# A change to a kernel

A Trainium2 kernel in Tile for eight cores. Each change is traced through the code before it is run; then its result is given, and at the end why.

## The inputs

From the reference program:

~~~python
D_MODEL = 2048
BATCH = 1
SEQ = 256
DEPTH = 1
MIX_WIDTH = D_MODEL
DN_WIDTH = MIX_WIDTH // 2
DN_HEAD_DIM = 128
DN_HEADS = DN_WIDTH // DN_HEAD_DIM
POOL_WIDTH = MIX_WIDTH - DN_WIDTH
POOL_WINDOWS = (2, 4, 8, 16)
POOL_GROUPS = len(POOL_WINDOWS)
POOL_GROUP_DIM = POOL_WIDTH // POOL_GROUPS
SHORT_CONV = 4
CHUNK = 64
D_FF = 5632
FFN_CONV = 3
EPS = 1e-6
IN_WIDTH = 4 * DN_WIDTH + 2 * DN_HEADS + POOL_WIDTH
kernel_name = "hybrid_gdn_pool_convffn"
_drawn_inputs = setup_float32
def setup_float32(seed: int = 0) -> dict:
    key = jax.random.key(0)
    ks = jax.random.split(key, 17)
    nrm = lambda k, shape, s: jax.random.normal(k, shape, dtype=jnp.float32) * s
    L = DEPTH
    dt = jnp.exp(jax.random.uniform(ks[5], (L, DN_HEADS), minval=math.log(1e-3), maxval=math.log(0.1)))
    return {
        "x": nrm(ks[0], (BATCH, SEQ, D_MODEL), 1.0),
        "norm1_w": 1.0 + nrm(ks[1], (L, D_MODEL), 0.02),
        "w_in": nrm(ks[2], (L, D_MODEL, IN_WIDTH), D_MODEL ** -0.5),
        "conv_qkv_w": nrm(ks[3], (L, SHORT_CONV, 3 * DN_WIDTH), SHORT_CONV ** -0.5),
        "a_log": jnp.log(jax.random.uniform(ks[4], (L, DN_HEADS), minval=1.0, maxval=16.0)),
        "dt_bias": dt + jnp.log(-jnp.expm1(-dt)),
        "out_norm_w": 1.0 + nrm(ks[6], (L, DN_HEAD_DIM), 0.02),
        "pool_w": nrm(ks[7], (L, POOL_GROUPS, POOL_GROUP_DIM, POOL_GROUP_DIM), POOL_GROUP_DIM ** -0.5),
        "pool_scale": 1.0 + nrm(ks[8], (L, POOL_WIDTH), 0.02),
        "w_out": nrm(ks[9], (L, MIX_WIDTH, D_MODEL), MIX_WIDTH ** -0.5),
        "norm2_w": 1.0 + nrm(ks[10], (L, D_MODEL), 0.02),
        "w_up": nrm(ks[11], (L, D_MODEL, 2 * D_FF), D_MODEL ** -0.5),
        "conv_ffn_w": nrm(ks[12], (L, FFN_CONV, 2 * D_FF), FFN_CONV ** -0.5),
        "conv_ffn_b": nrm(ks[13], (L, 2 * D_FF), 0.01),
        "w_down": nrm(ks[14], (L, D_FF, D_MODEL), D_FF ** -0.5),
        "final_norm_w": 1.0 + nrm(ks[15], (D_MODEL,), 0.02),
    }
def setup_float32(seed=0):
    import zlib
    import numpy as np
    out = dict(_drawn_inputs(seed))
    spreads = {}
    factors = {'norm1_w': 3.317,
     'out_norm_w': 24.589,
     'pool_scale': 20.493,
     'norm2_w': 13.902,
     'conv_ffn_b': 27.463,
     'final_norm_w': 7.525}
    for name, (base, spread) in spreads.items():
        noise = np.random.default_rng([zlib.crc32(name.encode()), seed]).standard_normal(out[name].shape)
        drawn = base * np.exp(spread * noise) if base else spread * noise
        out[name] = __import__('jax').numpy.asarray(drawn.astype(out[name].dtype))
    for name, factor in factors.items():
        out[name] = (out[name] * factor).astype(out[name].dtype)
    return out
def setup_inputs():
    return {k: jnp.asarray(v).astype(jnp.bfloat16) for k, v in setup_float32(0).items()}
~~~

## The kernel

This version passes the check below.

~~~python
from contextlib import ExitStack
import ml_dtypes
import numpy as np
import concourse.bass as bass
from concourse import mybir
BF = mybir.dt.bfloat16
F32 = mybir.dt.float32
I32 = mybir.dt.int32
AF = mybir.ActivationFunctionType
OP = mybir.AluOpType
MUL, ADD, SUB = OP.mult, OP.add, OP.subtract
GRP = [list(range(8))]
EPS = 1e-6
NEG = -1e30
def input_shard_spec():
    return {}
def _consts():
    i = np.arange(128)
    b8, b32 = ((i[:, None] // n == i[None, :] // n).astype(np.float32) for n in (8, 32))
    bf = np.concatenate([b8, b32 - b8, 1.0 - b32], axis=1).astype(ml_dtypes.bfloat16)
    t = np.arange(256)
    pw = np.zeros((8, 128, 2, 128), np.float32)
    for gi, w in enumerate((2, 4, 8, 16)):
        d = t[None, :] - t[:, None]
        m = ((d >= 0) & (d < w)) / np.minimum(t[None, :] + 1, w) - (d == 0)
        for half in range(2):
            win = m[112 * half:112 * half + 144, 128 * half:128 * half + 128]
            pw[2 * gi + half, :, 0] = win[0:128]
            pw[2 * gi + half, 0:16, 1] = win[128:144]
    return bf, pw.astype(ml_dtypes.bfloat16)
def kernel(tc, ins, outs):
    nc = tc.nc
    out = outs[0]
    cb_np, pw_np = _consts()
    cb_d = nc.inline_tensor(cb_np, name="cbf")
    pw_d = nc.inline_tensor(pw_np, name="poolmat")
    ds = bass.ds
    ET = mybir.EngineType
    es = ExitStack()
    sb = es.enter_context(tc.sbuf_pool(name="sb", bufs=1))
    wk = es.enter_context(tc.sbuf_pool(name="wk", bufs=2))
    fw = es.enter_context(tc.sbuf_pool(name="fw", bufs=3))
    front = tc.sbuf_pool(name="front", bufs=1)
    fr = front.__enter__()
    pa = es.enter_context(tc.psum_pool(name="pa", bufs=2))
    pg = es.enter_context(tc.psum_pool(name="pg", bufs=6))
    order = tc.manual_schedule(engines={ET.PE, ET.Activation, ET.DVE, ET.Pool})
    def acc(shape, dt=F32):
        return pa.tile(shape, dt, name="acc", tag="acc")
    def gps(shape, dt=F32):
        return pg.tile(shape, dt, name="gps", tag="gps")
    def hold(dma, after):
        tc.add_manual_dep(dma.ins, after.ins.name,
                          mybir.DependencyInfo(mybir.DependencyClass.Sync, mybir.DependencyReason.DATA), reason="DMA turn")
    HS = [slice(0, 128), slice(128, 256)]
    R2 = range(2)
    mm, dve, act, pool = nc.tensor.matmul, nc.vector, nc.scalar, nc.gpsimd
    x, w_in = ins["x"], ins["w_in"]
    wr = w_in[0].rearrange("(k p) c -> p k c", p=128)
    idb = sb.tile([128, 128], BF, name="idb")
    nrm1 = fr.tile([16, 128], BF, name="nrm1")
    taps = fr.tile([12, 128], BF, name="taps")
    pool.memset(idb[:], 0.0)
    pool.affine_select(out=idb[:], in_=idb[:], compare_op=OP.not_equal, fill=1.0, base=0, pattern=[[-1, 128]], channel_multiplier=1)
    negs = fr.tile([128, 2, 128], BF, name="negs")
    upf = fr.tile([128, 2, 128], F32, name="upf")
    neg_t, neg_s = negs[:, 0, :], negs[:, 1, :]
    act.dma_start(out=nrm1[:], in_=ins["norm1_w"][0].rearrange("(k p) -> k p", p=128))
    x_sb = fr.tile([128, 2, 2048], BF, name="x_sb")
    for h, n in ((0, 512), (1, 1024)):
        for c in range(0, 2048, n):
            nc.sync.dma_start(out=x_sb[:, h, c:c + n], in_=x[0, HS[h], c:c + n])
    pid = nc.sync.partition_id()
    gpid = pool.partition_id()
    vpid = dve.partition_id()
    tpid = nc.tensor.partition_id()
    grp = pid // 2
    adt = fr.tile([128, 2], BF, name="adt")
    pool.dma_start(out=adt[:, 0:1], in_=ins["a_log"][0:1, ds(gpid, 1)].to_broadcast([128, 1]))
    pool.dma_start(out=adt[:, 1:2], in_=ins["dt_bias"][0:1, ds(gpid, 1)].to_broadcast([128, 1]))
    cw = ins["conv_qkv_w"][0].rearrange("j (t c) -> t j c", t=3)
    for t in (1, 0, 2):
        pool.dma_start(out=taps[4 * t:4 * t + 4, :], in_=cw[t, :, ds(gpid * 128, 128)])
    prmB = fr.tile([128, 128], BF, name="prmB")
    pool.memset(prmB[:], 0.0)
    pool.memset(negs[:], 0.0)
    pool.memset(upf[:, 0, :], 1.0)
    pool.memset(upf[:, 1, :], -1.0)
    pool.affine_select(out=neg_t, in_=neg_t, compare_op=OP.is_ge, fill=NEG, base=0, pattern=[[1, 128]], channel_multiplier=-1)
    pool.affine_select(out=neg_s, in_=neg_s, compare_op=OP.is_gt, fill=NEG, base=0, pattern=[[-1, 128]], channel_multiplier=1)
    for i in R2:
        pool.affine_select(out=upf[:, i, :], in_=upf[:, i, :], compare_op=OP.is_ge, fill=0.0, base=0, pattern=[[1, 128]], channel_multiplier=-1)
    fcw, fcb = ins["conv_ffn_w"][0], ins["conv_ffn_b"]
    tiny = [(prmB[0:2, :], ins["norm2_w"][0, ds(pid * 256, 256)].rearrange("(k p) -> k p", p=128)),
            (prmB[2:4, :], ins["pool_scale"][0, ds(grp * 256, 256)].rearrange("(k p) -> k p", p=128))]
    for gi in R2:
        tiny += [(prmB[4 + 15 * gi:19 + 15 * gi, :], fcw[:, ds(pid * 704 + 5632 * gi, 640)].rearrange("j (r c) -> j r c", c=128)),
                 (prmB[34:37, 64 * gi:64 * gi + 64], fcw[:, ds(pid * 704 + 5632 * gi + 640, 64)]),
                 (prmB[37 + 5 * gi:42 + 5 * gi, :], fcb[0, ds(pid * 704 + 5632 * gi, 640)].rearrange("(r c) -> r c", c=128)),
                 (prmB[47:48, 64 * gi:64 * gi + 64], fcb[0:1, ds(pid * 704 + 5632 * gi + 640, 64)])]
    def load_tiny():
        if tiny:
            o_, i_ = tiny.pop(0)
            nc.sync.dma_start(out=o_, in_=i_)
    w_ba = fr.tile([128, 16, 16], BF, name="w_ba")
    nc.sync.dma_start(out=w_ba[:, :, :], in_=wr[:, :, 4096:4112])
    w_all = fr.tile([128, 4, 16, 128], BF, name="w_all")
    for kk in range(4):
        nc.sync.dma_start(out=w_all[:, 1, 4 * kk:4 * kk + 4, :], in_=wr[:, 4 * kk:4 * kk + 4, ds(1024 + pid * 128, 128)])
    cb = fr.tile([128, 3 * 128], BF, name="cb")
    nc.sync.dma_start(out=cb[:], in_=cb_d[:, :])
    def load_w(t):
        for kk in range(2):
            nc.sync.dma_start(out=w_all[:, t, 8 * kk:8 * kk + 8, :], in_=wr[:, 8 * kk:8 * kk + 8, ds(1024 * t + pid * 128, 128)])
            load_tiny()
    load_w(0)
    load_w(2)
    w_u = fr.tile([128, 16, 256], BF, name="w_u")
    for kk in range(2):
        nc.sync.dma_start(out=w_u[:, 8 * kk:8 * kk + 8, :], in_=wr[:, 8 * kk:8 * kk + 8, ds(4112 + grp * 256, 256)])
        load_tiny()
    pmat = fr.tile([128, 2, 128], BF, name="pmat")
    nc.sync.dma_start(out=pmat[:], in_=pw_d[ds(pid, 1)].rearrange("g p a t -> (g p) a t"))
    w_p = fr.tile([128, 2, 256], BF, name="w_p")
    nc.sync.dma_start(out=w_p[:], in_=ins["pool_w"][0, ds(grp, 1)].rearrange("g (a p) d -> p (g a) d", p=128))
    load_w(3)
    while tiny:
        load_tiny()
    onw = fr.tile([128, 128], BF, name="onw")
    nc.sync.dma_start(out=onw[:], in_=ins["out_norm_w"][0:1, :].to_broadcast([128, 128]))
    xs = fr.tile([128, 2, 256], BF, name="xs")
    nc.sync.dma_start(out=xs[:], in_=x[0, :, ds(pid * 256, 256)].rearrange("(h p) c -> p h c", p=128))
    w_o = fr.tile([128, 16, 256], BF, name="w_o")
    for kk in (1, 0):
        nc.sync.dma_start(out=w_o[:, 8 * kk:8 * kk + 8, :],
                          in_=ins["w_out"][0, 1024 * kk:1024 * kk + 1024, ds(pid * 256, 256)].rearrange("(k p) c -> p k c", p=128))
    wu = sb.tile([128, 16, 1408], BF, name="wu")
    wur = ins["w_up"][0].rearrange("(k p) c -> p k c", p=128)
    wu_dma = []
    for lo, n in ((0, 256), (256, 256), (512, 192)):
        for gi in R2:
            for kk in range(4):
                wu_dma.append(nc.sync.dma_start(out=wu[:, 4 * kk:4 * kk + 4, 704 * gi + lo:704 * gi + lo + n],
                                                in_=wur[:, 4 * kk:4 * kk + 4, ds(5632 * gi + pid * 704 + lo, n)]))
    wd = sb.tile([128, 8, 5, 256], BF, name="wd")
    wdr = ins["w_down"][0]
    wd_dma = []
    for s in range(5):
        for a in R2:
            wd_dma.append(nc.sync.dma_start(
                out=wd[:, 4 * a:4 * a + 4, s, :],
                in_=wdr.rearrange("(r f) c -> f r c", r=8)[128 * s:128 * s + 128, 4 * a:4 * a + 4, ds(pid * 256, 256)]))
    wd5 = sb.tile([128, 4, 256], BF, name="wd5")
    for r in range(8):
        nc.sync.dma_start(out=wd5[16 * r:16 * r + 16, :, :],
                          in_=wdr[704 * r + 640:704 * r + 704, ds(pid * 256, 256)].rearrange("(j p) c -> p j c", p=16))
    fnw = sb.tile([128, 256], BF, name="fnw")
    nc.sync.dma_start(out=fnw[:], in_=ins["final_norm_w"][ds(pid * 256, 256)].unsqueeze(0).to_broadcast([128, 256]))
    cst = sb.tile([128, 8], F32, name="cst")
    onec, mhalf = cst[:, 0:1], cst[:, 1:2]
    mhalf2, ebase2, epsc = cst[:, 5:7], cst[:, 3:5], cst[:, 7:8]
    phalf2 = sb.tile([128, 2], F32, name="phalf2")
    epsrow = sb.tile([1, 128], F32, name="epsrow")
    onesb = sb.tile([128, 128], BF, name="onesb")
    onesf = sb.tile([128, 128], F32, name="onesf")
    dummy = sb.tile([128, 1], F32, name="dummy")
    idf = sb.tile([128, 128], F32, name="idf")
    lvl = [cb[:, 128 * i:128 * i + 128] for i in range(3)]
    pc = fr.tile([128, 28], F32, name="pc")
    n1c = pc[:, 0:16]
    diag = fr.tile([128, 8, 128], BF, name="diag")
    eh2 = [sb.tile([128, 16, 128], BF, name=f"eh2{h}") for h in R2]
    ess = [sb.tile([8, 128], F32, name=f"ess{h}") for h in R2]
    ead = [fr.tile([128, 8, 128], BF, name=f"ead{h}") for h in R2]
    eap = fr.tile([128, 8, 256], BF, name="eap")
    ss1 = fr.tile([128, 2], F32, name="ss1")
    rstd1 = fr.tile([128, 2], F32, name="rstd1")
    xT = fr.tile([128, 16, 256], BF, name="xT")
    r1bc = fr.tile([128, 256], F32, name="r1bc")
    cols = sb.tile([128, 12, 2], F32, name="cols")
    _b, g, t0, _t, gc, ngc, ktl, egc, t1, rb, bl, e0 = (cols[:, i, :] for i in range(12))
    adf = fr.tile([128, 2], F32, name="adf")
    raw = fr.tile([128, 3, 260], BF, name="raw")
    s2 = fr.tile([128, 3, 256], BF, name="s2")
    sq_, sk_, sv_ = (s2[:, t, :] for t in range(3))
    ssq = fr.tile([128, 2, 2], F32, name="ssq")
    D = [fr.tile([128, 128], F32, name=f"D{h}") for h in R2]
    DT = [fr.tile([128, 128], F32, name=f"DT{h}") for h in R2]
    cvq = fr.tile([128, 256], F32, name="cvq")
    egrow = fr.tile([128, 128], F32, name="egrow")
    gb = [fr.tile([128, 128], F32, name=f"gb{h}") for h in R2]
    pcb = sb.tile([128, 48], F32, name="pcb")
    dve.memset(onec, 1.0)
    dve.memset(cst[:, 1:2], -0.5)
    dve.memset(cst[:, 3:5], float(np.e))
    dve.memset(cst[:, 5:7], -0.5)
    dve.memset(onesf[:], 1.0)
    dve.memset(epsc, EPS)
    dve.memset(phalf2[:], 0.5)
    dve.memset(epsrow[:], 4 * EPS)
    dve.memset(onesb[:], 1.0)
    dve.memset(raw[:, :, 0:3], 0.0)
    order.__enter__()
    act.activation(dummy[:], onec, AF.Ln)
    pp = gps([128, 16], BF)
    nc.tensor.transpose(pp[:], nrm1[:], idb[0:16, 0:16])
    dve.tensor_copy(n1c, pp[:])
    dve.tensor_copy(idf[:], idb[:])
    def transpose_x(h, kk):
        pt = (gps if kk % 2 else acc)([128, 4, 128], BF)
        for k in range(4):
            nc.tensor.transpose(pt[:, k, :], x_sb[:, h, (kk * 4 + k) * 128:(kk * 4 + k + 1) * 128], idb[:])
        dve.tensor_tensor(out=xT[:, kk * 4:kk * 4 + 4, HS[h]], in0=pt[:],
                          in1=n1c[:, kk * 4:kk * 4 + 4].unsqueeze(2).to_broadcast([128, 4, 128]), op=MUL)
    def square_x(h):
        act.activation(eh2[h][:].rearrange("p k t -> p (k t)"), x_sb[:, h, :], AF.Square, accum_out=ss1[:, h:h + 1])
    def warm(n):
        p = gps([128, 128])
        for i in range(n):
            mm(p[:], idb[:], idb[:], start=(i == 0), stop=(i == n - 1))
    def mk_diag(i, t):
        for j in range(4):
            c = 16 + 4 * t + j
            if t == 1:
                act.activation(diag[:, i + j, :], idb[:], AF.Copy, scale=pc[:, c:c + 1])
            else:
                pool.tensor_scalar(diag[:, i + j, :], idb[:], pc[:, c:c + 1], 0.0, op0=MUL, op1=ADD)
    pbs = []
    def logits(h):
        pb = gps([128, 2, 8])
        for k in range(16):
            mm(pb[:].rearrange("p t h -> p (t h)"), xT[:, k, HS[h]], w_ba[:, k, :], start=(k == 0), stop=(k == 15))
        pbs.append(pb)
    square_x(0)
    square_x(1)
    for h in R2:
        for kk in range(4):
            transpose_x(h, kk)
            if (h, kk) == (1, 2):
                dve.tensor_scalar(ss1[:], ss1[:], 1.0 / 2048, EPS, op0=MUL, op1=ADD)
        if h == 0:
            warm(2)
    pool.tensor_tensor(out=rstd1[:], in0=ss1[:], in1=mhalf2, op=OP.pow)
    pt_ = gps([128, 12], BF)
    nc.tensor.transpose(pt_[:], taps[:], idb[0:12, 0:12])
    logits(0)
    logits(1)
    pk = [acc([128, 128]) for _ in R2]
    def proj_k(h, lo, hi):
        for k in range(lo, hi):
            mm(pk[h][:], w_all[:, 1, k, :], xT[:, k, HS[h]], start=(k == 0), stop=(k == 15))
    dve.tensor_copy(pc[:, 16:28], pt_[:])
    mk_diag(0, 1)
    dve.tensor_copy(adf[:], adt[:])
    for h in R2:
        dve.tensor_scalar(t1[:, h:h + 1], pbs[h][:, 1, ds(vpid, 1)], rstd1[:, h:h + 1], adf[:, 1:2], op0=MUL, op1=ADD)
    dve.scalar_tensor_tensor(t0, t1, -1.0, t1, op0=MUL, op1=OP.min)
    pool.tensor_tensor(out=e0, in0=ebase2, in1=t0, op=OP.pow)
    pool.tensor_tensor(out=adf[:, 0:1], in0=cst[:, 3:4], in1=adf[:, 0:1], op=OP.pow)
    mk_diag(4, 2)
    dgs = []
    for h in R2:
        dg = wk.tile([128, 128], F32, name="dg")
        dve.tensor_scalar(dg[:], idf[:], rstd1[:, h:h + 1], None, op0=MUL)
        dgs.append(dg)
    for h in R2:
        dve.tensor_scalar(bl[:, h:h + 1], pbs[h][:, 0, ds(vpid, 1)], rstd1[:, h:h + 1], None, op0=MUL)
    nbeta = cols[:, 3, :]
    proj_k(0, 0, 8)
    rps = gps([128, 256])
    for h in R2:
        mm(rps[:, HS[h]], onesf[:], dgs[h][:], start=True, stop=True)
    act.activation(g, e0, AF.Ln, bias=onec)
    dve.tensor_copy(r1bc[:], rps[:])
    proj_k(0, 8, 16)
    proj_k(1, 0, 6)
    act.activation(t0, bl, AF.Tanh, scale=0.5)
    dve.scalar_tensor_tensor(g, t1, 0.0, g, op0=OP.max, op1=ADD)
    dve.tensor_scalar(g, g, adf[:, 0:1], -1.0, op0=MUL, op1=MUL)
    dve.tensor_tensor(out=raw[:, 1, 3:131], in0=pk[0][:], in1=r1bc[:, HS[0]], op=MUL)
    dve.tensor_scalar(gb[0][:], onesf[:], g[:, 0:1], None, op0=MUL)
    dve.tensor_scalar(nbeta, t0, 1.0, -0.5, op0=ADD, op1=MUL)
    pgc_ = []
    def cumsum():
        pgc = gps([128, 2, 2])
        mm(pgc[:, 0, :], upf[:, 0, :], g, start=True, stop=True)
        mm(pgc[:, 1, :], onesf[:], g, start=True, stop=True)
        def post():
            dve.tensor_copy(gc, pgc[:, 0, :])
            dve.tensor_scalar(ngc, pgc[:, 0, :], -1.0, None, op0=MUL)
            dve.tensor_tensor(out=ktl, in0=pgc[:, 1, :], in1=gc, op=SUB)
            act.activation(egc, gc, AF.Exp)
            act.activation(ktl, ktl, AF.Exp)
        return post
    def decay(h):
        p = gps([128, 128])
        mm(p[:], gb[h][:], upf[:, 1, :], start=True, stop=False)
        mm(p[:], upf[:, 0, :], gb[h][:], start=False, stop=False)
        mm(p[:], idb[:], neg_s, start=False, stop=True)
        act.activation(D[h][:], p[:], AF.Exp)
    def decay_t(h):
        p = gps([128, 128])
        mm(p[:], gb[h][:], upf[:, 0, :], start=True, stop=True)
        def post():
            if h == 1:
                act.activation(egrow[:], p[:], AF.Exp)
            dve.tensor_tensor(out=DT[h][:], in0=p[:], in1=neg_t, op=ADD)
            return lambda: act.activation(DT[h][:], DT[h][:], AF.Exp, bias=ngc[:, h:h + 1])
        return post
    def conv_k(h, p):
        for j in range(4):
            mm(p, diag[:, j, :], raw[:, 1, 128 * h + j:128 * h + j + 128], start=(j == 0), stop=(j == 3))
    def conv_q():
        c = cvq
        pool.tensor_scalar(c[:], raw[:, 0, 0:256], pc[:, 16:17], 0.0, op0=MUL, op1=ADD)
        for j in range(1, 4):
            tp = wk.tile([128, 256], F32, name="tapq")
            pool.tensor_scalar(tp[:], raw[:, 0, j:j + 256], pc[:, 16 + j:17 + j], 0.0, op0=MUL, op1=ADD)
            pool.tensor_tensor(out=c[:], in0=c[:], in1=tp[:], op=ADD)
    def conv_v():
        cur["cv"] = acc([128, 256])
        for j in range(4):
            mm(cur["cv"][:], diag[:, 4 + j, :], raw[:, 2, j:j + 256], start=(j == 0), stop=(j == 3))
    def silu2(t, sl, p):
        n = sl.stop - sl.start
        th = wk.tile([128, 256], F32, name="th")
        act.activation(th[:, 0:n], p, AF.Tanh, scale=0.5)
        dve.scalar_tensor_tensor(s2[:, t, sl], th[:, 0:n], 1.0, p, op0=ADD, op1=MUL)
    def sumsq_q():
        sq = wk.tile([128, 256], BF, name="sq")
        dve.tensor_tensor(out=sq[:], in0=s2[:, 0, :], in1=s2[:, 0, :], op=MUL)
        def post():
            pss = gps([128, 2])
            for h in R2:
                mm(pss[:, h:h + 1], sq[:, HS[h]], onesb[:, 0:1], start=True, stop=True)
            return lambda: dve.tensor_scalar(epsq[:], pss[:], 4 * EPS, 128 * EPS, op0=ADD, op1=MUL)
        return post
    def w_(nm, h, dt=BF):
        return wk.tile([128, 128], dt, name=nm, tag=f"{nm}{h}")
    TT = [None, None]
    rk = fr.tile([128, 2], F32, name="rk")
    def inverse(h):
        pq = gps([128, 128])
        conv_k(h, pq[:])
        silu2(1, HS[h], pq[:])
        if h == 0:
            decay(0)
        yield 1
        p = gps([128, 128])
        mm(p[:], sk_[:, HS[h]], sk_[:, HS[h]], start=True, stop=True)
        sq = wk.tile([128, 128], BF, name="sqk")
        dve.tensor_tensor(out=sq[:], in0=sk_[:, HS[h]], in1=sk_[:, HS[h]], op=MUL)
        pss = gps([128, 1])
        mm(pss[:], epsrow[:], onesf[0:1, 0:1], start=True, stop=False)
        mm(pss[:], sq[:], onesb[:, 0:1], start=False, stop=True)
        dve.tensor_scalar(D[h][:], D[h][:], nbeta[:, h:h + 1], None, op0=MUL)
        dve.reciprocal(rk[:, h:h + 1], pss[:])
        M = w_("M", h)
        dve.scalar_tensor_tensor(M[:], p[:], rk[:, h:h + 1], D[h][:], op0=MUL, op1=MUL)
        yield 1
        p = gps([128, 128], BF)
        nc.tensor.transpose(p[:], M[:], idb[:])
        P, PT, T = w_("P", h), w_("PT", h), w_("T", h)
        dve.tensor_tensor(out=P[:], in0=M[:], in1=lvl[0], op=MUL)
        dve.tensor_tensor(out=PT[:], in0=p[:], in1=lvl[0], op=MUL)
        dve.tensor_tensor(out=T[:], in0=P[:], in1=idb[:], op=ADD)
        Mo = [None] * 3
        for i in (1, 2):
            Mo[i] = fr.tile([128, 128], BF, name=f"Mo{h}{i}")
            pool.tensor_tensor(out=Mo[i][:], in0=M[:], in1=lvl[i], op=MUL)
        yield 1
        pA, pB = gps([128, 128]), gps([128, 128])
        mm(pB[:], P[:], PT[:], start=True, stop=True)
        mm(pA[:], PT[:], P[:], start=True, stop=True)
        P2, P2T, Q2T = w_("P2", h), w_("P2T", h), w_("Q2T", h)
        act.copy(P2T[:], pB[:])
        dve.tensor_tensor(out=Q2T[:], in0=pB[:], in1=idb[:], op=ADD)
        act.copy(P2[:], pA[:])
        yield 1
        pA, pB = gps([128, 128]), gps([128, 128])
        mm(pA[:], Q2T[:], T[:], start=True, stop=True)
        mm(pB[:], P2[:], P2T[:], start=True, stop=True)
        T2, Q4T = w_("T2", h), w_("Q4T", h)
        act.copy(T2[:], pA[:])
        dve.tensor_tensor(out=Q4T[:], in0=pB[:], in1=idb[:], op=ADD)
        yield 1
        pA, pB = gps([128, 128]), gps([128, 128])
        mm(pA[:], Q4T[:], T2[:], start=True, stop=True)
        mm(pB[:], T2[:], Q4T[:], start=True, stop=True)
        T, Tt = w_("T", h), w_("Tt", h)
        act.copy(T[:], pA[:])
        dve.tensor_copy(Tt[:], pB[:])
        yield 1
        for i in (1, 2):
            pA, pB = gps([128, 128]), gps([128, 128])
            mm(pB[:], Mo[i][:], Tt[:], start=True, stop=True)
            mm(pA[:], Tt[:], Mo[i][:], start=True, stop=True)
            N, NT, NI = w_("N", h), w_("NT", h), w_("NI", h)
            dve.tensor_tensor(out=NI[:], in0=pB[:], in1=idb[:], op=ADD)
            act.copy(NT[:], pB[:])
            act.copy(N[:], pA[:])
            yield 1
            pA, pB = gps([128, 128]), gps([128, 128])
            mm(pA[:], NI[:], T[:], start=True, stop=True)
            mm(pB[:], N[:], NT[:], start=True, stop=True)
            Y, N2 = w_("Y", h), w_("N2", h)
            act.copy(Y[:], pA[:])
            dve.tensor_tensor(out=N2[:], in0=pB[:], in1=idb[:], op=ADD)
            yield 1
            pB = gps([128, 128])
            mm(pB[:], Y[:], N2[:], start=True, stop=True)
            Tt = w_("Tt", h)
            if i < 2:
                pA = gps([128, 128])
                mm(pA[:], N2[:], Y[:], start=True, stop=True)
                T = w_("T", h)
                act.copy(T[:], pA[:])
            dve.tensor_copy(Tt[:], pB[:])
            TT[h] = Tt
            yield 1
    epsq = fr.tile([128, 2], F32, name="epsq")
    nege = fr.tile([128, 2], F32, name="nege")
    vb = [fr.tile([128, 128], BF, name=f"vb{h}") for h in R2]
    QT = [fr.tile([128, 128], BF, name=f"QT{h}") for h in R2]
    ktm = fr.tile([128, 128], BF, name="ktm")
    qg = fr.tile([128, 128], BF, name="qg")
    gate = fr.tile([128, 2, 128], BF, name="gate")
    uT = fr.tile([128, 2, 144], BF, name="uT")
    yA = fr.tile([128, 256], BF, name="yA")
    yB = fr.tile([16, 256], BF, name="yB")
    opT = fr.tile([128, 2, 128], BF, name="opT")
    woff, vwoff = (tpid % 2) * 112, (vpid % 2) * 112
    cur = {}
    def pj(t, lo, hi):
        if lo == 0:
            cur[t] = acc([128, 256])
        for k in range(lo, hi):
            mm(cur[t][:], w_all[:, t, k, :], xT[:, k, :], start=(k == 0), stop=(k == 15))
    def pj_raw(t):
        dve.tensor_tensor(out=raw[:, t, 3:259], in0=cur[t][:], in1=r1bc[:], op=MUL)
    def pj_silu(t):
        src = (cur["cv"] if t else cvq)[:]
        th = wk.tile([128, 256], F32, name="th")
        act.activation(th[:], src, AF.Tanh, scale=0.5)
        return lambda: dve.scalar_tensor_tensor(s2[:, t, :], th[:], 1.0, src, op0=ADD, op1=MUL)
    def pj_u(c, lo, hi):
        if lo == 0:
            cur["u", c] = acc([128, 144])
        for k in range(lo, hi):
            mm(cur["u", c][:], w_u[:, k, 128 * c:128 * c + 128], xT[:, k, ds(woff, 144)], start=(k == 0), stop=(k == 15))
    def ev_u(c):
        dve.tensor_tensor(out=uT[:, c, :], in0=cur["u", c][:], in1=r1bc[:, ds(vwoff, 144)], op=MUL)
    def pool_mix():
        pA, pB = acc([128, 256]), gps([16, 256])
        for c in R2:
            mm(pA[:], uT[:, c, 0:128], w_p[:, c, :], start=(c == 0), stop=(c == 1))
        for c in R2:
            mm(pB[:], uT[:, c, 128:144], w_p[:, c, :], start=(c == 0), stop=(c == 1))
        def post():
            dve.tensor_copy(yA[:], pA[:])
            act.copy(yB[:], pB[:])
        return post
    def pool_out():
        p = acc([128, 2, 128])
        for c in R2:
            mm(p[:, c, :], yA[:, 128 * c:128 * c + 128], pmat[:, 0, :], start=True, stop=False)
            mm(p[:, c, :], yB[:, 128 * c:128 * c + 128], pmat[0:16, 1, :], start=False, stop=True)
        def post():
            for c in R2:
                dve.tensor_scalar(opT[:, c, :], p[:, c, :], pcb[:, 2 + c:3 + c], None, op0=MUL)
            send(cc, 0, eap[:], opT[:].rearrange("p c t -> p (c t)"), FW)
        return post
    def pj_z(h, lo, hi):
        if lo == 0:
            cur["z", h] = acc([128, 128])
        for k in range(lo, hi):
            mm(cur["z", h][:], xT[:, k, HS[h]], w_all[:, 3, k, :], start=(k == 0), stop=(k == 15))
    def ev_z(h):
        zt = wk.tile([128, 128], F32, name="zt")
        th = wk.tile([128, 128], F32, name="thz")
        dve.tensor_scalar(zt[:], cur["z", h][:], rstd1[:, h:h + 1], 0.5, op0=MUL, op1=MUL)
        act.activation(th[:], zt[:], AF.Tanh)
        def post():
            dve.scalar_tensor_tensor(zt[:], th[:], 1.0, zt[:], op0=ADD, op1=MUL)
            dve.tensor_tensor(out=gate[:, h, :], in0=zt[:], in1=onw[:], op=MUL)
        return post
    def mk_vb(h):
        p = gps([128, 128], BF)
        nc.tensor.transpose(p[:], sv_[:, HS[h]], idb[:])
        return lambda: dve.tensor_scalar(vb[h][:], p[:], rb[:, h:h + 1], None, op0=MUL)
    def mk_qt(h):
        p = gps([128, 128])
        mm(p[:], sk_[:, HS[h]], sq_[:, HS[h]], start=True, stop=True)
        return lambda: dve.tensor_tensor(out=QT[h][:], in0=p[:], in1=DT[h][:], op=MUL)
    def mk_ktm():
        p = gps([128, 128], BF)
        nc.tensor.transpose(p[:], sk_[:, HS[0]], idb[:])
        return lambda: dve.tensor_scalar(ktm[:], p[:], ktl[:, 0:1], None, op0=MUL)
    def mk_qg():
        dve.tensor_tensor(out=qg[:], in0=sq_[:, HS[1]], in1=egrow[:], op=MUL)
    def mk_rb():
        pool.tensor_tensor(out=rb, in0=rk[:], in1=phalf2[:], op=OP.pow)
    def mk_rb2():
        dve.scalar_tensor_tensor(rb, rb, -0.5, nbeta, op0=MUL, op1=MUL)
        dve.tensor_tensor(out=nege[:], in0=rk[:], in1=nbeta, op=MUL)
        dve.tensor_tensor(out=nege[:], in0=nege[:], in1=egc, op=MUL)
    def raw_k1():
        dve.tensor_tensor(out=raw[:, 1, 131:259], in0=pk[1][:], in1=r1bc[:, HS[1]], op=MUL)
        dve.tensor_scalar(gb[1][:], onesf[:], g[:, 1:2], None, op0=MUL)
    def mk_pcb():
        p = gps([128, 128], BF)
        nc.tensor.transpose(p[:], prmB[:], idb[:])
        return lambda: act.copy(pcb[:], p[:, 0:48])
    S1 = fr.tile([128, 128], BF, name="S1")
    rhsB = fr.tile([128, 128], BF, name="rhsB")
    wv = [fr.tile([128, 128], BF, name=f"wv{h}") for h in R2]
    po, osc = [None, None], [None, None]
    odT = [fr.tile([128, 128], BF, name=f"odT{h}") for h in R2]
    def mk_wv(h):
        p = gps([128, 128])
        mm(p[:], TT[h][:], (rhsB if h else vb[0])[:], start=True, stop=True)
        dve.tensor_copy(wv[h][:], p[:])
    def mk_po(h):
        po[h] = gps([128, 128])
        if h == 1:
            mm(po[h][:], qg[:], S1[:], start=True, stop=False)
        mm(po[h][:], QT[h][:], wv[h][:], start=(h == 0), stop=True)
        oj = wk.tile([128, 128], BF, name="oj")
        osc[h] = wk.tile([128, 4], F32, name="osc")
        act.activation(oj[:], po[h][:], AF.Square, accum_out=osc[h][:, 0:1])
    def mk_s1():
        p = gps([128, 128])
        mm(p[:], ktm[:], wv[0][:], start=True, stop=True)
        dve.tensor_copy(S1[:], p[:])
    def mk_rhs():
        p = gps([128, 128])
        mm(p[:], sk_[:, HS[1]], S1[:], start=True, stop=True)
        dve.scalar_tensor_tensor(rhsB[:], p[:], nege[:, 1:2], vb[1][:], op0=MUL, op1=ADD)
    def nrm_o(h):
        dve.tensor_scalar(osc[h][:, 1:2], osc[h][:, 0:1], 1.0 / 128, epsq[:, h:h + 1], op0=MUL, op1=ADD)
        pool.tensor_tensor(out=osc[h][:, 2:3], in0=osc[h][:, 1:2], in1=mhalf, op=OP.pow)
    def mk_od(h):
        od = wk.tile([128, 128], BF, name="od")
        dve.scalar_tensor_tensor(od[:], po[h][:], osc[h][:, 2:3], gate[:, h, :], op0=MUL, op1=MUL)
        p = gps([128, 128], BF)
        nc.tensor.transpose(p[:], od[:], idb[:])
        return act.copy(odT[h][:], p[:])
    pend = []
    def send(cc, i, every, mine, pat):
        pend.append((i, every, cc.remote_dma_broadcast_einops(every, mine, remote_sem=cc.sems[i], repeat=pat)))
    def recv(cc, i):
        es_ = [e for e in pend if e[0] == i]
        if es_:
            cc.wait_inc(cc.sems[i], sum(e[2] for e in es_), acquire=[e[1] for e in es_])
        for e in es_:
            pend.remove(e)
    def up_mm(h, i):
        p = gps([128, 128])
        for k in range(16):
            if i < 10:
                base = i * 128 if i < 5 else 704 + (i - 5) * 128
                w = wu[:, k, base:base + 128]
            else:
                w = wmix[0][:, k, :]
            mm(p[:], w, eh2[h][:, k, :], start=(k == 0), stop=(k == 15))
        return p
    wmix = []
    x2f = sb.tile([128, 2, 256], F32, name="x2f")
    rbc = [sb.tile([128, 128], F32, name=f"rbc{h}") for h in R2]
    FW = "R p f -> S p R f"
    e2 = [eh2[h][:].rearrange("p (r m) t -> p r m t", m=2) for h in R2]
    with tc.collective(replica_groups=GRP, shared_outs=[eap[:], ead[0][:], ead[1][:], ess[0][:], e2[0], ess[1][:], e2[1]], sems=7) as cc:
        iA, iB = inverse(0), inverse(1)
        next(iA)
        proj_k(1, 6, 14)
        next(iA)
        proj_k(1, 14, 16)
        pj(0, 0, 3)
        next(iA)
        raw_k1()
        pj(0, 3, 6)
        units = lambda f, t, lo, hi, c=1, w=1: [(c, (lambda k=k: f(t, k, k + w))) for k in range(lo, hi, w)]
        fill = units(pj, 0, 6, 8) + [(3, lambda: decay(1))] + units(pj, 0, 8, 16) + [(1, cumsum), (0, lambda: pj_raw(0)), (0, mk_rb)]
        fill += units(pj, 2, 0, 4) + [(0, conv_q), (2, lambda: decay_t(0))] + units(pj, 2, 4, 10) + [(2, lambda: decay_t(1))] + units(pj, 2, 10, 16)
        fill += units(pj_u, 0, 0, 2, 1.13, 2) + [(0, lambda: pj_raw(2))] + units(pj_u, 0, 2, 8, 1.13, 2) + [(4, conv_v)] + units(pj_u, 0, 8, 12, 1.13, 2)
        fill += [(0, lambda: pj_silu(0)), (0, lambda: pj_silu(2))] + units(pj_u, 0, 12, 16, 1.13, 2) + units(pj_u, 1, 0, 2, 1.13, 2)
        fill += [(0, lambda: ev_u(0)), (1, sumsq_q), (0, mk_rb2, "rb2")] + units(pj_u, 1, 2, 8, 1.13, 2)
        fill += [(1, lambda: mk_vb(0), "vb0"), (1, lambda: mk_qt(0), "qt0")] + units(pj_u, 1, 8, 16, 1.13, 2)
        fill += units(pj_z, 0, 0, 4, 1, 2) + [(0, lambda: ev_u(1)), (1, mk_pcb), (1, mk_ktm, "ktm")] + units(pj_z, 0, 4, 8, 1, 2)
        fill += [(4, pool_mix), (1, lambda: mk_vb(1), "vb1"), (0, mk_qg, "qg")] + units(pj_z, 0, 8, 16, 1, 2)
        fill += [(2, pool_out), (0, lambda: ev_z(0)), (1, lambda: mk_qt(1), "qt1")]
        fill += units(pj_z, 1, 0, 16, 1, 2) + [(0, lambda: ev_z(1))]
        posts, done = [], set()
        def step(name, f):
            r = f()
            if callable(r):
                posts.append((name, r))
            else:
                done.add(name)
        def need(*names):
            while not done.issuperset(names):
                spend(1)
        def spend(n):
            now = posts[:]
            posts.clear()
            for f in now:
                step(*f)
            while fill and (n > 0 or fill[0][0] == 0):
                c, f, *name = fill.pop(0)
                step(name[0] if name else None, f)
                n -= c
        def scan_a():
            need("vb0")
            mk_wv(0)
            yield 1
            need("qt0", "ktm")
            mk_po(0)
            mk_s1()
            nrm_o(0)
            yield 1
        b, rest = 1, scan_a()
        while b != 0:
            if next(iA, 0) == 0:
                next(rest, 0)
            spend(2.5)
            b = next(iB, 0)
            spend(2.5)
        for _ in rest:
            spend(2)
        need("vb1", "rb2")
        mk_rhs()
        spend(2)
        mk_wv(1)
        while fill or posts:
            spend(99)
        tA = mk_od(0)
        send(cc, 1, ead[0][:], odT[0][:], FW)
        mk_po(1)
        nrm_o(1)
        wps = {}
        def w_out_pre(h):
            wps[h] = [acc([128, 128]) for _ in R2]
            for m in R2:
                mm(wps[h][m][:], xs[:, h, HS[m]], idb[:], start=True, stop=False)
            if h == 0:
                recv(cc, 0)
            for m in R2:
                for r in range(8):
                    mm(wps[h][m][:], w_o[:, 8 + r, HS[m]], eap[:, 2 * (r // 2) + h, HS[r % 2]], start=False, stop=False)
        def w_out_half(h):
            h2s = wk.tile([128, 2, 128], BF, name="h2s")
            x2q = wk.tile([128, 2, 128], BF, name="x2q")
            ps_ = wps[h]
            recv(cc, 1 + h)
            for m in R2:
                for r in range(8):
                    mm(ps_[m][:], w_o[:, r, HS[m]], ead[h][:, r, :], start=False, stop=(r == 7))
                act.activation(x2q[:, m, :], ps_[m][:], AF.Square)
                last = dve.tensor_scalar(h2s[:, m, :], ps_[m][:], pcb[:, m:m + 1], None, op0=MUL)
            ps = gps([1, 128])
            for m in R2:
                mm(ps[:], onesb[:, 0:1], x2q[:, m, :], start=(m == 0), stop=(m == 1))
            ssr = wk.tile([1, 128], F32, name="ssr")
            dve.tensor_copy(ssr[:], ps[:])
            for m in R2:
                dve.tensor_copy(x2f[:, m, HS[h]], ps_[m][:])
            send(cc, 4 + 2 * h, e2[h], h2s[:], "R p m t -> S p R m t")
            if h == 0:
                send(cc, 3, ess[0][:], ssr[:], "R p f -> S (R p) f")
            return last, ssr
        nsc = {}
        def norm2_a(h):
            pb = gps([128, 1])
            mm(pb[:], ess[h][:], onesf[0:8, 0:1], start=True, stop=True)
            sc = nsc[h] = wk.tile([128, 2], F32, name="sc")
            dve.tensor_scalar(sc[:, 0:1], pb[:], 1.0 / 2048, EPS, op0=MUL, op1=ADD)
            pool.tensor_tensor(out=sc[:, 1:2], in0=sc[:, 0:1], in1=mhalf, op=OP.pow)
            nsc[h] = wk.tile([128, 128], F32, name="dg")
            dve.tensor_scalar(nsc[h][:], idf[:], sc[:, 1:2], None, op0=MUL)
        def norm2_b(h):
            pr = gps([128, 128])
            mm(pr[:], onesf[:], nsc[h][:], start=True, stop=True)
            act.copy(rbc[h][:], pr[:])
        w_out_pre(0)
        tB = mk_od(1)
        send(cc, 2, ead[1][:], odT[1][:], FW)
        oA, _ = w_out_half(0)
        act.activation(dummy[:], onec, AF.Silu)
        w_out_pre(1)
        oB, ssrB = w_out_half(1)
        for lo, hi, after in ((6, 8, tA), (8, 10, oA), (10, 99, oB)):
            for d in wu_dma[lo:hi]:
                hold(d, after)
        recv(cc, 3)
        recv(cc, 4)
        p0 = up_mm(0, 0)
        norm2_a(0)
        send(cc, 5, ess[1][:], ssrB[:], "R p f -> S (R p) f")
        p1 = up_mm(0, 1)
        norm2_b(0)
        recv(cc, 5)
        recv(cc, 6)
    order.__exit__(None, None, None)
    front.__exit__(None, None, None)
    bk = es.enter_context(tc.sbuf_pool(name="back", bufs=1, reuse_waits="tile"))
    ub = bk.tile([128, 11, 258], BF, name="ub")
    dve.memset(ub[:, :, 0:2], 0.0)
    wmix.append(bk.tile([128, 16, 128], BF, name="wmix"))
    eact = [bk.tile([128, 8, 256], BF, name=f"eact{s}") for s in range(5)]
    eact5 = bk.tile([128, 4, 256], BF, name="eact5")
    actp = [bk.tile([128, 256], BF, name=f"actp{s}") for s in range(6)]
    efin = [bk.tile([128, 8, 129], I32, name=f"efin{h}") for h in R2]
    yacc = [[acc([128, 256])], [acc([128, 128]), gps([128, 128])]]
    def residual():
        for h in R2:
            for m in R2:
                y = yacc[h][m * h]
                o = 0 if h else 128 * m
                mm(y[:, o:o + 128], x2f[:, m, HS[h]], idf[:], start=(m == 0 or h == 1), stop=False, skip_group_check=True)
    def up_ev(h, i, p):
        o = 2 + h * 128
        dve.tensor_tensor(out=ub[:, i, o:o + 128], in0=p[:], in1=rbc[h][:], op=MUL)
        if i < 10:
            g_, r_ = divmod(i, 5)
            tap = [4 + 15 * g_ + 5 * j + r_ for j in range(3)]
            b_ = 37 + 5 * g_ + r_
        else:
            tap, b_ = [34, 35, 36], 47
        c0 = fw.tile([128, 128], F32, name="c0")
        c1 = fw.tile([128, 128], F32, name="c1")
        c2 = fw.tile([128, 128], BF, name="c2", tag=f"c2_{i}", bufs=1)
        act.activation(c0[:], ub[:, i, o:o + 128], AF.Identity, scale=pcb[:, tap[2]:tap[2] + 1], bias=pcb[:, b_:b_ + 1])
        dve.scalar_tensor_tensor(c1[:], ub[:, i, o - 1:o + 127], pcb[:, tap[1]:tap[1] + 1], c0[:], op0=MUL, op1=ADD)
        dve.scalar_tensor_tensor(c2[:], ub[:, i, o - 2:o + 126], pcb[:, tap[0]:tap[0] + 1], c1[:], op0=MUL, op1=ADD)
        return c2
    def up_tile(h, i):
        return up_ev(h, i, up_mm(h, i))
    glus = {}
    def glu(s, h, cg, cv):
        sg = fw.tile([128, 128], BF, name="sg")
        if s < 5:
            act.activation(sg[:], cg[:], AF.Silu)
            glus[s, h] = dve.tensor_tensor(out=actp[s][:, HS[h]], in0=sg[:], in1=cv[:], op=MUL)
        else:
            act.activation(sg[64:128, :], cg[0:64, :], AF.Silu)
            dve.tensor_tensor(out=actp[s][64:128, HS[h]], in0=sg[64:128, :], in1=cg[64:128, :], op=MUL)
    order = tc.manual_schedule(engines={ET.PE, ET.Pool})
    order.__enter__()
    outs_act = [e[:] for e in eact] + [eact5[:]]
    with tc.collective(replica_groups=GRP, shared_outs=outs_act, sems=6) as cc:
        for ss in ((0, 1), (2, 3), (4, 5)):
            if ss[0] == 4:
                for g_ in R2:
                    w_c = dve.tensor_copy(wmix[0][:, :, 64 * g_:64 * g_ + 64], wu[:, :, 704 * g_ + 640:704 * g_ + 704])
                    hold(w_c, glus[2, 1])
            for h in R2:
                if ss[0] == 0 and h == 0:
                    cg = [up_ev(0, 0, p0), up_ev(0, 1, p1)]
                elif ss[0] == 0:
                    p0 = up_mm(1, 0)
                    norm2_b(1)
                    cg = [up_ev(1, 0, p0), up_tile(1, 1)]
                else:
                    cg = [up_tile(h, s) for s in ss if s < 5]
                for j, s in enumerate(ss):
                    if s == 5:
                        cg.append(up_tile(h, 10))
                        sqrt_in = cg[1]
                    cv = up_tile(h, 5 + s) if s < 5 else None
                    glu(s, h, cg[j], cv)
                    if s == 1 and h == 0:
                        norm2_a(1)
                        residual()
                    if h == 1:
                        if s < 5:
                            send(cc, s, eact[s][:], actp[s][:], FW)
                        else:
                            for jj in range(4):
                                send(cc, s, eact5[:, jj, :], actp[s][64 + 16 * jj:80 + 16 * jj, :], "R p f -> S (R p) f")
            if ss[0] == 2:
                recv(cc, 0)
                recv(cc, 1)
        for s in range(2, 6):
            recv(cc, s)
    act.activation(dummy[:], sqrt_in[:, 0:1], AF.Sqrt, scale=0.0, bias=onec)
    CP = [[(0, 256)], [(0, 128), (128, 256)]]
    osb = [bk.tile([128, 8, 256], BF, name=f"osb{h}") for h in R2]
    ssf = [wk.tile([128, 2], F32, name=f"ssf{h}") for h in R2]
    sst = [wk.tile([128, 3], F32, name=f"sst{h}") for h in R2]
    def down(h, ci, lo_s, hi_s):
        lo, hi = CP[h][ci]
        for s in range(lo_s, min(hi_s, 5)):
            for r in range(8):
                mm(yacc[h][ci][:], eact[s][:, r, HS[h]], wd[:, r, s, lo:hi], start=False, stop=False, skip_group_check=True)
        if hi_s == 6:
            for a in range(4):
                mm(yacc[h][ci][:], eact5[:, a, HS[h]], wd5[:, a, lo:hi], start=False, stop=(a == 3), skip_group_check=True)
    def finish(h, ci, cc, slot):
        lo, hi = CP[h][ci]
        n, last, p = (hi - lo) // 2, ci == len(CP[h]) - 1, yacc[h][ci]
        fin = wk.tile([128, n + last], I32, name="fin", tag=f"fin{h}{ci}", bufs=1)
        fj = wk.tile([128, 256], BF, name="fj")
        act.activation(fj[:, lo:hi], p[:], AF.Square, accum_out=ssf[h][:, ci:ci + 1])
        dve.tensor_tensor(out=fin[:, 0:n].bitcast(BF), in0=p[:], in1=fnw[:, lo:hi], op=MUL)
        if last and ci:
            dve.tensor_tensor(out=fin[:, n:n + 1].bitcast(F32), in0=ssf[h][:, 0:1], in1=ssf[h][:, 1:2], op=ADD)
        elif last:
            dve.tensor_copy(fin[:, n:n + 1].bitcast(F32), ssf[h][:, 0:1])
        send(cc, slot, efin[h][:, :, lo // 2:hi // 2 + last], fin[:], FW)
    def store(h):
        st = sst[h]
        dve.reduce_sum(st[:, 0:1], efin[h][:, :, 128:129].bitcast(F32).rearrange("p r o -> p (r o)"), axis=mybir.AxisListType.X)
        act.activation(st[:, 1:2], st[:, 0:1], AF.Sqrt, scale=1.0 / 2048, bias=epsc)
        dve.reciprocal(st[:, 2:3], st[:, 1:2])
        for c in range(4):
            rs = slice(2 * c, 2 * c + 2)
            if h == 1 and c == 1:
                act.activation(osb[h][:, rs, :], efin[h][:, rs, 0:128].bitcast(BF), AF.Copy, scale=st[:, 2:3])
            else:
                dve.tensor_scalar(osb[h][:, rs, :], efin[h][:, rs, 0:128].bitcast(BF), st[:, 2:3], None, op0=MUL)
            (nc.scalar if h == 1 and c % 2 else nc.sync).dma_start(out=out[0, HS[h], 512 * c:512 * c + 512],
                                                             in_=osb[h][:, rs, :].rearrange("p r c -> p (r c)"))
    with tc.collective(replica_groups=GRP, shared_outs=[efin[0][:], efin[1][:]], sems=3) as cc:
        down(0, 0, 0, 4)
        down(1, 0, 0, 4)
        down(0, 0, 4, 6)
        finish(0, 0, cc, 0)
        down(1, 0, 4, 6)
        finish(1, 0, cc, 1)
        down(1, 1, 0, 6)
        recv(cc, 0)
        store(0)
        finish(1, 1, cc, 2)
        recv(cc, 1)
        recv(cc, 2)
    store(1)
    order.__exit__(None, None, None)
    es.close()
~~~

## The check

Each version is built for the chip and then run in the instruction-level simulator with its race detector on. The run must end, and the outputs must be finite and agree with the reference within bounds. A version can fail by a data race, a semaphore race, a deadlock, NaN or inf, wrong values, a read of memory that it has not written, or a refusal by the build. The simulator fills memory that was never written with NaN and refuses most reads of bytes that still belong to an earlier tile. Tile gives a tile its slot at its first write; tiles of one tag take their slots in the order in which the code first writes them, while other ready work may be reordered; a deadlock over slots is found when the kernel is built. The race detector takes semaphore waits and drains, with what follows from them, as order. Queue order serves between TensorE's matmuls and transposes, except in the row-tile case below; on another engine it does not order a compute instruction's write after an earlier compute instruction's read, whatever the distance. It also counts as data races, when nothing orders them, two engines on one PSUM bank and 32-partition quadrant, reads included; two matmuls from different row tiles of one tiling mode into one bank and quadrant; and two Pool instructions in which different Q7 cores both read or both write the same 16 partitions, the cores being counted from each operand's start partition. A wait on an engine's compute instruction covers its earlier compute instructions. Most reads of SBUF or PSUM bytes last written under another tensor's name are refused, padding included.

## Change 1, to the kernel above

~~~diff
--- before.py
+++ after.py
@@ -134,6 +134,8 @@
     for kk in (1, 0):
         nc.sync.dma_start(out=w_o[:, 8 * kk:8 * kk + 8, :],
                           in_=ins["w_out"][0, 1024 * kk:1024 * kk + 1024, ds(pid * 256, 256)].rearrange("(k p) c -> p k c", p=128))
+    fnw = sb.tile([128, 256], BF, name="fnw")
+    nc.sync.dma_start(out=fnw[:], in_=ins["final_norm_w"][ds(pid * 256, 256)].unsqueeze(0).to_broadcast([128, 256]))
     wu = sb.tile([128, 16, 1408], BF, name="wu")
     wur = ins["w_up"][0].rearrange("(k p) c -> p k c", p=128)
     wu_dma = []
@@ -154,8 +156,6 @@
     for r in range(8):
         nc.sync.dma_start(out=wd5[16 * r:16 * r + 16, :, :],
                           in_=wdr[704 * r + 640:704 * r + 704, ds(pid * 256, 256)].rearrange("(j p) c -> p j c", p=16))
-    fnw = sb.tile([128, 256], BF, name="fnw")
-    nc.sync.dma_start(out=fnw[:], in_=ins["final_norm_w"][ds(pid * 256, 256)].unsqueeze(0).to_broadcast([128, 256]))
     cst = sb.tile([128, 8], F32, name="cst")
     onec, mhalf = cst[:, 0:1], cst[:, 1:2]
     mhalf2, ebase2, epsc = cst[:, 5:7], cst[:, 3:5], cst[:, 7:8]
@@ -544,7 +544,7 @@
         dve.scalar_tensor_tensor(od[:], po[h][:], osc[h][:, 2:3], gate[:, h, :], op0=MUL, op1=MUL)
         p = gps([128, 128], BF)
         nc.tensor.transpose(p[:], od[:], idb[:])
-        return act.copy(odT[h][:], p[:])
+        return lambda: act.copy(odT[h][:], p[:])
     pend = []
     def send(cc, i, every, mine, pat):
         pend.append((i, every, cc.remote_dma_broadcast_einops(every, mine, remote_sem=cc.sems[i], repeat=pat)))
@@ -580,7 +580,7 @@
         raw_k1()
         pj(0, 3, 6)
         units = lambda f, t, lo, hi, c=1, w=1: [(c, (lambda k=k: f(t, k, k + w))) for k in range(lo, hi, w)]
-        fill = units(pj, 0, 6, 8) + [(3, lambda: decay(1))] + units(pj, 0, 8, 16) + [(1, cumsum), (0, lambda: pj_raw(0)), (0, mk_rb)]
+        fill = units(pj, 0, 6, 8) + [(3, lambda: decay(1), "D1")] + units(pj, 0, 8, 16) + [(1, cumsum), (0, lambda: pj_raw(0)), (0, mk_rb)]
         fill += units(pj, 2, 0, 4) + [(0, conv_q), (2, lambda: decay_t(0))] + units(pj, 2, 4, 10) + [(2, lambda: decay_t(1))] + units(pj, 2, 10, 16)
         fill += units(pj_u, 0, 0, 2, 1.13, 2) + [(0, lambda: pj_raw(2))] + units(pj_u, 0, 2, 8, 1.13, 2) + [(4, conv_v)] + units(pj_u, 0, 8, 12, 1.13, 2)
         fill += [(0, lambda: pj_silu(0)), (0, lambda: pj_silu(2))] + units(pj_u, 0, 12, 16, 1.13, 2) + units(pj_u, 1, 0, 2, 1.13, 2)
@@ -588,8 +588,8 @@
         fill += [(1, lambda: mk_vb(0), "vb0"), (1, lambda: mk_qt(0), "qt0")] + units(pj_u, 1, 8, 16, 1.13, 2)
         fill += units(pj_z, 0, 0, 4, 1, 2) + [(0, lambda: ev_u(1)), (1, mk_pcb), (1, mk_ktm, "ktm")] + units(pj_z, 0, 4, 8, 1, 2)
         fill += [(4, pool_mix), (1, lambda: mk_vb(1), "vb1"), (0, mk_qg, "qg")] + units(pj_z, 0, 8, 16, 1, 2)
-        fill += [(2, pool_out), (0, lambda: ev_z(0)), (1, lambda: mk_qt(1), "qt1")]
-        fill += units(pj_z, 1, 0, 16, 1, 2) + [(0, lambda: ev_z(1))]
+        fill += [(2, pool_out), (0, lambda: ev_z(0), "gate0"), (1, lambda: mk_qt(1), "qt1")]
+        fill += units(pj_z, 1, 0, 16, 1, 2) + [(0, lambda: ev_z(1), "gate1")]
         posts, done = [], set()
         def step(name, f):
             r = f()
@@ -618,45 +618,57 @@
             mk_s1()
             nrm_o(0)
             yield 1
-        b, rest = 1, scan_a()
+        b, rest, turn = 1, scan_a(), 0
         while b != 0:
             if next(iA, 0) == 0:
                 next(rest, 0)
-            spend(2.5)
-            b = next(iB, 0)
-            spend(2.5)
+            spend(3)
+            if turn > 1:
+                b = next(iB, 0)
+                spend(2)
+            elif turn == 1:
+                need("D1")
+            turn += 1
         for _ in rest:
             spend(2)
+        need("gate0")
+        od = mk_od(0)
         need("vb1", "rb2")
         mk_rhs()
+        tA = od()
+        send(cc, 1, ead[0][:], odT[0][:], FW)
         spend(2)
         mk_wv(1)
         while fill or posts:
             spend(99)
-        tA = mk_od(0)
-        send(cc, 1, ead[0][:], odT[0][:], FW)
         mk_po(1)
         nrm_o(1)
         wps = {}
-        def w_out_pre(h):
-            wps[h] = [acc([128, 128]) for _ in R2]
-            for m in R2:
-                mm(wps[h][m][:], xs[:, h, HS[m]], idb[:], start=True, stop=False)
-            if h == 0:
+        def w_out_mm(h, pool_part):
+            if pool_part:
                 recv(cc, 0)
+            else:
+                wps[h] = [acc([128, 128]) for _ in R2]
+                for m in R2:
+                    mm(wps[h][m][:], xs[:, h, HS[m]], idb[:], start=True, stop=False)
+                recv(cc, 1 + h)
             for m in R2:
                 for r in range(8):
-                    mm(wps[h][m][:], w_o[:, 8 + r, HS[m]], eap[:, 2 * (r // 2) + h, HS[r % 2]], start=False, stop=False)
+                    w = w_o[:, 8 * pool_part + r, HS[m]]
+                    e = eap[:, 2 * (r // 2) + h, HS[r % 2]] if pool_part else ead[h][:, r, :]
+                    mm(wps[h][m][:], w, e, start=False, stop=bool(pool_part) and r == 7)
+                if pool_part:
+                    w_out_ev(h, m)
+        x2 = {}
+        def w_out_ev(h, m):
+            if m == 0:
+                x2[h] = [wk.tile([128, 2, 128], BF, name=nm) for nm in ("h2s", "x2q")]
+            h2s, x2q = x2[h]
+            act.activation(x2q[:, m, :], wps[h][m][:], AF.Square)
+            x2[h, "last"] = dve.tensor_scalar(h2s[:, m, :], wps[h][m][:], pcb[:, m:m + 1], None, op0=MUL)
         def w_out_half(h):
-            h2s = wk.tile([128, 2, 128], BF, name="h2s")
-            x2q = wk.tile([128, 2, 128], BF, name="x2q")
-            ps_ = wps[h]
-            recv(cc, 1 + h)
-            for m in R2:
-                for r in range(8):
-                    mm(ps_[m][:], w_o[:, r, HS[m]], ead[h][:, r, :], start=False, stop=(r == 7))
-                act.activation(x2q[:, m, :], ps_[m][:], AF.Square)
-                last = dve.tensor_scalar(h2s[:, m, :], ps_[m][:], pcb[:, m:m + 1], None, op0=MUL)
+            h2s, x2q = x2[h]
+            ps_, last = wps[h], x2[h, "last"]
             ps = gps([1, 128])
             for m in R2:
                 mm(ps[:], onesb[:, 0:1], x2q[:, m, :], start=(m == 0), stop=(m == 1))
@@ -681,20 +693,22 @@
             pr = gps([128, 128])
             mm(pr[:], onesf[:], nsc[h][:], start=True, stop=True)
             act.copy(rbc[h][:], pr[:])
-        w_out_pre(0)
-        tB = mk_od(1)
+        w_out_mm(0, 0)
+        tB = mk_od(1)()
         send(cc, 2, ead[1][:], odT[1][:], FW)
+        w_out_mm(0, 1)
         oA, _ = w_out_half(0)
         act.activation(dummy[:], onec, AF.Silu)
-        w_out_pre(1)
+        w_out_mm(1, 0)
+        w_out_mm(1, 1)
         oB, ssrB = w_out_half(1)
-        for lo, hi, after in ((6, 8, tA), (8, 10, oA), (10, 99, oB)):
+        for lo, hi, after in ((8, 10, tA), (10, 12, oA), (12, 99, oB)):
             for d in wu_dma[lo:hi]:
                 hold(d, after)
         recv(cc, 3)
         recv(cc, 4)
+        norm2_a(0)
         p0 = up_mm(0, 0)
-        norm2_a(0)
         send(cc, 5, ess[1][:], ssrB[:], "R p f -> S (R p) f")
         p1 = up_mm(0, 1)
         norm2_b(0)
@@ -782,6 +796,9 @@
                 recv(cc, 1)
         for s in range(2, 6):
             recv(cc, s)
+    order.__exit__(None, None, None)
+    order = tc.manual_schedule(engines={ET.PE, ET.Activation, ET.DVE, ET.Pool})
+    order.__enter__()
     act.activation(dummy[:], sqrt_in[:, 0:1], AF.Sqrt, scale=0.0, bias=onec)
     CP = [[(0, 256)], [(0, 128), (128, 256)]]
     osb = [bk.tile([128, 8, 256], BF, name=f"osb{h}") for h in R2]
@@ -822,10 +839,10 @@
                                                              in_=osb[h][:, rs, :].rearrange("p r c -> p (r c)"))
     with tc.collective(replica_groups=GRP, shared_outs=[efin[0][:], efin[1][:]], sems=3) as cc:
         down(0, 0, 0, 4)
-        down(1, 0, 0, 4)
+        down(1, 0, 0, 2)
         down(0, 0, 4, 6)
         finish(0, 0, cc, 0)
-        down(1, 0, 4, 6)
+        down(1, 0, 2, 6)
         finish(1, 0, cc, 1)
         down(1, 1, 0, 6)
         recv(cc, 0)
~~~

### Trace

1. The diff, hunk by hunk.
 - `fnw` load: the tile and its sync-queue DMA move ahead of `wu`. Same shape, [128, 256] BF.
 - `mk_od`: the final `act.copy` into `odT[h]` becomes a returned lambda. Its `gps` tile `p` stays live longer.
 - `fill`: names "D1", "gate0", "gate1" are added. The order and costs are unchanged.
 - Main loop: `spend(2.5)` twice becomes `spend(3)` each turn, with `next(iB, 0)` and `spend(2)` only from turn 2. It touches what iB writes, `rk[:, 1:2]`, `D[1]`, `TT[1]` and `gps` slots among it.
 - `mk_od(0)` and send 1 move up among `need` and `mk_rhs`.
 - `w_out_pre`/`w_out_half` become `w_out_mm`/`w_out_ev`: `acc` banks, `eap`, `ead`, sems 0 to 2, tags h2s and x2q.
 - `hold` ranges shift by two; `norm2_a(0)` goes before `up_mm(0, 0)`.
 - A second manual schedule over four engines starts before the tail; the `down(1, 0, ...)` split moves from 4 to 2.

2. `fnw`. The single writer is the moved DMA. The first reader is `finish`, through `in1=fnw[:, lo:hi]`. The tile is in the same pool with the same bytes, and the reader comes far later. Closed.

3. The main loop by hand. Before it, `next(iA)` has run three times, so inverse(0) has passed `dve.reciprocal(rk[:, h:h + 1], pss[:])` with h = 0, and `rk[:, 0:1]` is written. iB has not started. `fill` begins: pj 6, pj 7 (cost 1 each), `decay(1)` (cost 3), pj 8 to 15 (eight units of 1), `cumsum` (1), `pj_raw(0)` (0), `mk_rb` (0).
 - Turn 0: `spend(3)`: pj 6 leaves n = 2, pj 7 leaves 1, `decay(1)` leaves -2. The next entry costs 1, so the loop stops. `decay` returns None, so `done` gets "D1".
 - Turn 1: `spend(3)`: pj 8, 9, 10 leave n = 0; the next costs 1, stop. `need("D1")` returns at once.
 - Turn 2: `spend(3)`: pj 11, 12, 13. Then `next(iB, 0)` for the first time: `conv_k(1)`, `silu2`, yield. Then `spend(2)`: pj 14, 15 leave n = 0; `cumsum` costs 1, stop.
 - Turn 3: iA, then `spend(3)`: `cumsum` leaves 2, `pj_raw(0)` is free, `mk_rb` is free and runs now. Only after this `spend(3)` does the second `next(iB, 0)` run.

4. Does `mk_rb` need something from iB's second stage? Its line is `pool.tensor_tensor(out=rb, in0=rk[:], in1=phalf2[:], op=OP.pow)`, and `rk[:]` is both columns of `rk = fr.tile([128, 2], F32, name="rk")`. Column 1 has one writer, the `reciprocal` in inverse(1), which stands after the first `yield 1`. That is the second `next(iB, 0)`, in turn 3 after the `spend(3)` that ran `mk_rb`. The read precedes the only write.

5. Would the old loop have had the same order? Old turn 0: pj 6, pj 7, `decay(1)`; iB stage 1; pj 8, 9, 10. Old turn 1: pj 11, 12, 13; iB stage 2, writing `rk[:, 1:2]`; then pj 14, 15, `cumsum`, `pj_raw(0)`, `mk_rb`. There the write came first. The new loop delays iB by two turns, while `need("D1")` protects only `D[1]`.

6. Can the scheduler put the write first all the same? Pool and DVE are both in the engines of `tc.manual_schedule`, and dependencies come from code order: a read traced before a write makes the write wait on the read, not the reverse. No memset of `rk` is printed; the `dve.memset` lines cover `cst`, `onesf`, `phalf2`, `epsrow`, `onesb` and `raw`. So column 1 is read unwritten on every schedule. Tile `rk` is in a one-buffer pool under its own name, and no earlier tile is seen to hold those bytes, so they are NaN fill.

7. Where does it go? `rb[:, 1:2]` becomes NaN; `mk_rb2` multiplies it in place; `mk_vb(1)` scales `vb[1]` by it, and `mk_rhs` adds `vb[1]` into `rhsB`. The second half of every head would be spoiled. `mk_rb2` sits much later, but `mk_rb` is never run again.

8. `mk_od(0)` early. `need("gate0")` runs `ev_z(0)` and its post, since a callable result goes to `posts` and the name enters `done` when the post returns. "vb1" and "rb2" stand before "gate0" in `fill`. Between the transpose into `p` and `od()` come `mk_rhs`, with one `gps` tile, and at most a few posts. Six `gps` slots do not look exhausted, so no slot cycle shows. `odT[0]` is written by `od()` before `send(cc, 1, ...)`.

9. `w_out_mm`. Half 0: two `acc` tiles, x matmuls with `start=True`, `recv(cc, 1)`, eight matmuls each, later `recv(cc, 0)` and eight more with `stop` at r = 7. Send 0 is in `pool_out`'s post, flushed by `while fill or posts`. Each `acc` tile is its own bank, so the two open groups do not clear each other's bits; the Trainium skill's PSUM page gives the zero region as one bank. `w_out_half(0)` reads `wps[0]` last before `w_out_mm(1, 0)` takes the two slots again. Closed.

10. `hold` ranges. `wu_dma` has 24 entries; 8:10, 10:12 and 12:99 cover 8 to 23. The holders `tA`, `oA`, `oB` are all emitted engine instructions that do not depend on `wu`. Closed.

11. Tail. `down(1, 0, 0, 2)` then `down(1, 0, 2, 6)` cover s = 0 to 4 once, and `hi_s == 6` adds `eact5` with the stop. Each `yacc` bank gets its same sum. `norm2_a(0)` follows `recv(cc, 3)`, so `ess[0]` is there. Closed.

12. Weighing. One fault, certain on every schedule: in turn 3 `mk_rb` reads `rk[:, 1:2]` before iB's `reciprocal` has written it. It comes early, ahead of any later place examined. The first thing met is a read of never-written bytes, whose NaN fill would then run into `rb` and the output; the read itself is the nearer name than the NaN that follows.

Verdict before the run: it reads memory that it has not written, or goes out of bounds (chance of passing: 3 in 100).

### Result

The version read memory that it had not written, or went out of bounds.

~~~text
concourse.bass_interp.WorkerFailure: Worker process crashed during simulation: 1 (exit code 1), 2 (exit code 1), 3 (exit code 1), 4 (exit code 1), 5 (exit code 1), 6 (exit code 1), 7 (exit code 1), 8 (exit code 1)
Worker 1 raised RuntimeError: Attempt to read data for sbuf tensor rk_440 (id: 62) accessed memory that's partially uninitialized
(The other workers' errors are in this exception's `raised`, and on stderr.)
~~~

## Trying a fix

Steps 4 and 6 found it: the message's sbuf tensor `rk_440` is `rk`, partially uninitialized because column 1 lacks its `reciprocal`. A repair must trace `mk_rb` after inverse(1)'s second stage; behind `conv_q` it falls in turn 3's `spend(2)`, keeping the new loop whole.

~~~diff
--- before.py
+++ after.py
@@ -581,6 +581,6 @@
         pj(0, 3, 6)
         units = lambda f, t, lo, hi, c=1, w=1: [(c, (lambda k=k: f(t, k, k + w))) for k in range(lo, hi, w)]
-        fill = units(pj, 0, 6, 8) + [(3, lambda: decay(1), "D1")] + units(pj, 0, 8, 16) + [(1, cumsum), (0, lambda: pj_raw(0)), (0, mk_rb)]
-        fill += units(pj, 2, 0, 4) + [(0, conv_q), (2, lambda: decay_t(0))] + units(pj, 2, 4, 10) + [(2, lambda: decay_t(1))] + units(pj, 2, 10, 16)
+        fill = units(pj, 0, 6, 8) + [(3, lambda: decay(1), "D1")] + units(pj, 0, 8, 16) + [(1, cumsum), (0, lambda: pj_raw(0))]
+        fill += units(pj, 2, 0, 4) + [(0, conv_q), (0, mk_rb), (2, lambda: decay_t(0))] + units(pj, 2, 4, 10) + [(2, lambda: decay_t(1))] + units(pj, 2, 10, 16)
         fill += units(pj_u, 0, 0, 2, 1.13, 2) + [(0, lambda: pj_raw(2))] + units(pj_u, 0, 2, 8, 1.13, 2) + [(4, conv_v)] + units(pj_u, 0, 8, 12, 1.13, 2)
         fill += [(0, lambda: pj_silu(0)), (0, lambda: pj_silu(2))] + units(pj_u, 0, 12, 16, 1.13, 2) + units(pj_u, 1, 0, 2, 1.13, 2)
~~~

Turn 3's `spend(3)` now ends after two units of `pj(2)`; iB then writes `rk[:, 1:2]`, and `spend(2)` takes two more units, `conv_q` and `mk_rb`. `mk_rb2` follows only in turn 9. No cost or tile changes, and Pool waits only on work traced earlier. The remaining risk is a fault hidden in the reordered output projection or in the four-engine tail, which looks small. Chance of passing: 88 in 100.

The patched version passed the check.

The pass confirms that `mk_rb` behind `conv_q` reads `rk` after both writes; the patched version was not run on a chip. It cures the fault and keeps every other line of change 1. It gives up only the chance to compute `rb` on Pool ahead of `conv_q`. Moving `mk_rb` directly ahead of `sumsq_q` would do as well, since `mk_rb2` comes after that.

## Why change 1 failed

The rule that decides is that a read must follow its write in traced order; it comes from the code and the message. In the passing kernel iB's second stage fell in turn 1, before the spend that reached `mk_rb`, though no name guarded it. A chip would be harmed too (not run): `rb[:, 1:2]` would come from stale bytes and is never recomputed, so `vb[1]` is wrong.

The trace in hindsight. Steps 3 and 4 decided it. Recounted, the spends of steps 3 and 5 hold. Three side remarks are wrong, without effect on the verdict. Step 9 has send 0 flushed by `while fill or posts`, but `pool_out` stands before "gate0" in `fill`, so its post has run by the time `need("gate0")` returns. Step 6's list of `dve.memset` lines leaves out the one for `ub`, which does not touch `rk`. Step 8 has `need("gate0")` run `ev_z(0)` and its post, but replaying the spends runs `ev_z(0)` in turn 11 and its post in turn 12, so `need("gate0")` finds the name in `done` and returns at once.

Step 8's "do not look exhausted" was a judgement without a slot count, and step 6 leaned on what was seen of earlier tiles; the message confirms unwritten bytes. The patched version keeps the early `mk_od(0)`, the `w_out_mm` order, the hold ranges and the `down` split, so its pass settles those doubts for the check.

To carry over. When a change delays one generator against a cost-driven filler list, replay the spends and find, for each filler item that reads anything the delayed generator writes, the stage that writes it; here the guard on "D1" covers `D[1]` and not `rk`.
